# A change to a kernel

A Trainium2 kernel in raw Bass. Each change is traced through the code before it is run; then its result is given, and at the end why.

## The inputs

From the reference program:

~~~python
D_MODEL = 2048
BATCH = 1
SEQ = 512
DEPTH = 1
HG_HEADS = 8
HG_HEAD_DIM = 128
HG_WIDTH = HG_HEADS * HG_HEAD_DIM
ML_HEADS = 4
ML_QK_DIM = 128
ML_V_DIM = 256
ML_QK_WIDTH = ML_HEADS * ML_QK_DIM
ML_V_WIDTH = ML_HEADS * ML_V_DIM
ML_CONV = 4
CHUNK = 64
D_FF = 5632
FFN_CONV = 3
EPS = 1e-6
SPLIT_SIZES = (HG_WIDTH, HG_WIDTH, HG_WIDTH, HG_WIDTH, 2 * ML_QK_WIDTH, ML_V_WIDTH, ML_V_WIDTH, ML_HEADS, ML_HEADS, D_MODEL, D_MODEL)
IN_WIDTH = sum(SPLIT_SIZES)
FG_OFFSET = sum(SPLIT_SIZES[:8])
kernel_name = "hybrid_hgrn2_mlstm_convffn_block"
_drawn_inputs = setup_inputs
def setup_inputs(seed: int = 0) -> dict:
    key = jax.random.key(seed)
    ks = jax.random.split(key, 24)
    f32 = jnp.float32
    def nrm(k, shape, scale):
        return jax.random.normal(k, shape, f32) * scale
    def gains(k, shape):
        return 1.0 + nrm(k, shape, 0.05)
    b_in = nrm(ks[6], (DEPTH, IN_WIDTH), 0.02)
    b_in = b_in.at[:, FG_OFFSET:FG_OFFSET + ML_HEADS].add(jnp.linspace(3.0, 6.0, ML_HEADS, dtype=f32))
    return {
        "x": nrm(ks[0], (BATCH, SEQ, D_MODEL), 1.0),
        "norm_mix_pre": gains(ks[1], (DEPTH, D_MODEL)),
        "norm_mix_post": gains(ks[2], (DEPTH, D_MODEL)),
        "norm_ffn_pre": gains(ks[3], (DEPTH, D_MODEL)),
        "norm_ffn_post": gains(ks[4], (DEPTH, D_MODEL)),
        "w_in": nrm(ks[5], (DEPTH, D_MODEL, IN_WIDTH), D_MODEL ** -0.5),
        "b_in": b_in,
        "hg_lb_logits": nrm(ks[7], (DEPTH + 1, HG_WIDTH), 0.1),
        "hg_norm": gains(ks[8], (DEPTH, HG_WIDTH)),
        "ml_conv_w": nrm(ks[9], (DEPTH, ML_CONV, 2 * ML_QK_WIDTH), ML_CONV ** -0.5),
        "ml_conv_b": nrm(ks[10], (DEPTH, 2 * ML_QK_WIDTH), 0.02),
        "ml_norm": gains(ks[11], (DEPTH, ML_V_WIDTH)),
        "w_up_a": nrm(ks[12], (DEPTH, HG_WIDTH, D_MODEL), HG_WIDTH ** -0.5),
        "w_up_b": nrm(ks[13], (DEPTH, ML_V_WIDTH, D_MODEL), ML_V_WIDTH ** -0.5),
        "w_out": nrm(ks[14], (DEPTH, D_MODEL, D_MODEL), D_MODEL ** -0.5),
        "ffn_w_gate": nrm(ks[15], (DEPTH, D_MODEL, D_FF), D_MODEL ** -0.5),
        "ffn_w_up": nrm(ks[16], (DEPTH, D_MODEL, D_FF), D_MODEL ** -0.5),
        "ffn_conv_w": nrm(ks[17], (DEPTH, FFN_CONV, D_FF), FFN_CONV ** -0.5),
        "ffn_conv_b": nrm(ks[18], (DEPTH, D_FF), 0.02),
        "ffn_w_down": nrm(ks[19], (DEPTH, D_FF, D_MODEL), D_FF ** -0.5),
    }
def setup_inputs(seed=0):
    import zlib
    import numpy as np
    out = dict(_drawn_inputs(seed))
    spreads = {}
    factors = {'hg_lb_logits': 6.629, 'ml_conv_b': 6.63, 'ffn_conv_b': 4.901}
    for name, (base, spread) in spreads.items():
        noise = np.random.default_rng([zlib.crc32(name.encode()), seed]).standard_normal(out[name].shape)
        drawn = base * np.exp(spread * noise) if base else spread * noise
        out[name] = __import__('jax').numpy.asarray(drawn.astype(out[name].dtype))
    for name, factor in factors.items():
        out[name] = (out[name] * factor).astype(out[name].dtype)
    return out
~~~

## The kernel

This version passes the check below. Parts that the changes do not touch are left out, as marked.

~~~python
from contextlib import ExitStack
import concourse.bass as bass
from concourse import mybir
ALU = mybir.AluOpType
ACT = mybir.ActivationFunctionType
AX = mybir.AxisListType
F32 = mybir.dt.float32
F32R = mybir.dt.float32r
ds = bass.ds
P = 128
D = 2048
T = 512
# ... lines 13 to 19 left out
FG = 4
# ... lines 21 to 59 left out
FF_STEPS = FT // FG
LAST = FF_STEPS - 1
PAIRS = 4
HALF = KT // 2
# ... lines 64 to 66 left out
D1, D2, D3, D4, D5, D6, D7 = range(11, 18)
DOWN = 10
# ... lines 69 to 72 left out
HALF_TIME = [(2, G1), (2, G5), (2, G6), (2, G2), (2, G7), (2, G3), (0, D7), (2, G4), (1, D7),
             (3, G1), (3, G5), (3, G6), (3, G2), (3, G7), (3, G3), (0, D1), (3, G4), (1, D1)]
FIRST = OPENING + [(1, q) for q in (G6, G7, G3, G4)] + HALF_TIME
BOTH = [(0, G1), (0, G5), (0, G6), (0, G3), (0, D5), (0, G7), (0, D6), (0, G2), (1, D5), (0, G4), (1, D6), (0, D3),
        (1, G1), (1, D3), (1, G2), (0, D4), (1, G5), (1, G6), (0, D2), (1, G7), (1, G3), (1, D4), (1, G4), (1, D2)]
MIDDLE = BOTH + HALF_TIME
# ... lines 79 to 81 left out
DOWNS = [op for op in MIDDLE if op[1] > DOWN]
DOWN_X = len([op for op in BOTH if op[1] > DOWN])
# ... lines 84 to 96 left out
            ((3, A22),), ((0, B21Y), (0, B22X), (1, B11X)), ((0, B22Y), (2, A21), (0, B11X)), ((1, B11Y), (0, B12X)),
            ((2, A11), (3, A12)), ((1, B12Y),), ((0, B11Y), (1, B22Y), (1, B21Y), (3, A21)), ((0, B12Y), (1, A12), (1, B22X)))
LANDINGS_FIRST = (((2, A22),), ((0, A11), (1, A21), (1, B12X)), ((1, A11), (2, A12)), ((0, A12), (1, A22), (3, A11)),
                  ((0, A22), (3, A22)), ((0, B22X), (1, B11X)), ((2, A21), (0, B11X)), ((0, B12X),),
                  ((2, A11), (3, A12)), ((0, A21),), ((3, A21),), ((1, A12), (1, B22X)))
CELL_AFTER = {(0, S1): (-1, 3, G2), (0, S2): (-1, 3, G4), (0, S4): (-1, 1, D1), (0, LO1): (-1, 3, G6),
              (0, V2): (0, 0, G5), (0, LO6): (0, 0, G3), (1, V2): (0, 0, G6),
              (1, LO1): (0, 1, D5), (1, LO2): (0, 0, D3), (1, S1): (0, 0, G4), (1, S2): (0, 1, D6), (1, S4): (0, 1, G1),
              (2, S1): (0, 1, D4), (2, S2): (0, 1, G4), (2, S4): (0, 1, G3),
              (3, LO1): (0, 0, D7), (3, S2): (0, 2, G3), (3, S4): (0, 1, D7)}
CELL_AFTER_FIRST = {(1, S1): (0, 0, G3), (1, S2): (0, 0, G2), (1, S4): (0, 0, G7), (2, S1): (0, 0, G4)}
CELL_AFTER_FINAL = {(3, LO1): (0, 0, D2), (3, S1): (0, 1, G6), (3, S4): (0, 2, G1)}
SUMS = ((0, S1), (0, S3), (0, S2), (0, S4), (0, V1), (0, V2), (1, V1), (1, V2), (0, V4), (1, S1), (1, S2), (1, S4), (1, S3), (1, V4),
        (2, S1), (2, S2), (2, S4), (2, S3), (0, V3), (1, V3), (3, S1), (3, S2), (3, S4), (3, S3))
SUMS_FIRST = ((0, S1), (0, S2), (0, S4), (0, S3), (1, S1), (1, S2), (1, S4), (1, S3),
              (2, S1), (2, S3), (2, S2), (2, S4)) + SUMS[18:]
SUMS_AT = {0: ((0, S4),), 1: ((0, V1),), 2: ((0, V2),), 5: ((1, V1),), 6: ((1, V2),), 12: ((0, V4),),
           13: ((1, S1),), 14: ((1, S2),), 15: ((1, S4),), 16: ((1, S3),), 18: ((1, V4),), 22: ((2, S1),), 23: ((2, S2),),
           24: ((2, S4),), 25: ((2, S3),), 26: ((0, V3),), 29: ((1, V3),), 31: ((3, S1),), 32: ((3, S2),), 33: ((3, S4),),
           34: ((3, S3),), 37: ((4, S1),), 40: ((4, S3),), 41: ((4, S2),)}
SUMS_AT_FIRST = {12: ((2, S1),), 13: ((2, S3), (2, S2)), 14: ((2, S4),)}
SUMS_AT_FINAL = {29: ((3, S1),), 30: ((3, S2),), 31: ((3, S4),), 32: ((3, S3),)}
ACT_ORDER = (D5, D6, D3, D4, D2, D7, D1)
ACT_SUMS = (S1, S2, S4, S3)
ACT_SUM_AT = {0: S1, 1: S2, 3: S4, 27: S3}
# ... lines 122 to 130 stand in the diff
OPENING_BANKS = (4, 6, 5, 7, 6, 6, 4, 4, 4)
HALVES = ((0, 1), (2, 3))
OUT_HALVES = ((2, (0, 1), 0), (3, (0, 1), 2), (2, (2, 3), 4), (3, (2, 3), 2))
OUT_AT = {(block, n): 8 + 2 * k + s for k, (block, tiles, _) in enumerate(OUT_HALVES) for s, n in enumerate(tiles)}
OUT_BANK = {(block, n): bank + s for block, tiles, bank in OUT_HALVES for s, n in enumerate(tiles)}
PB = 0
PB_GATES = 56
PLB = 88
PHG = 104
PML = 112
PCB = 120
PCW = 128
PFB = 160
PFW0 = 204
PFW1 = 256
def build(nc, x, norm_mix_pre, norm_mix_post, norm_ffn_pre, norm_ffn_post, w_in, b_in, hg_lb_logits, hg_norm,
          ml_conv_w, ml_conv_b, ml_norm, w_up_a, w_up_b, w_out, ffn_w_gate, ffn_w_up, ffn_conv_w, ffn_conv_b,
          ffn_w_down, out):
    x_d = x.rearrange("b t d -> (b t) d")
    out_d = out.rearrange("b t d -> (b t) d")
    def ktiles(w):
        return w.rearrange("l (j p) n -> p (l j) n", p=P)
    w_in_d, w_out_d, w_gate_d, w_up_d, w_down_d = map(ktiles, (w_in, w_out, ffn_w_gate, ffn_w_up, ffn_w_down))
    up_a_d, up_b_d = ktiles(w_up_a), ktiles(w_up_b)
    def row_on_all(v, a, n):
        return v[0:1, a:a + n].broadcast_to([P, n])
    gates_d = nc.dram_tensor("merge_gates", (2, KT, P, T), F32).ap()
# ... lines 158 to 164 stand in the diff
        def sem(name):
            return ctx.enter_context(nc.semaphore(name))
        small = sb("small", [P, 264])
        m_prev = sb("m_prev", [ML_H, TT + 1])
        ident = sb("ident", [P, P])
        here = nc.sbuf_base
        sb("to_line", [P, (-here % LINE) // 4])
        assert nc.sbuf_base % LINE == 0
        with ExitStack() as over:
            h_both = over.enter_context(nc.sbuf_tensor("h", [P, 2, KT, T], F32R))
            h_hi, h_lo = h_both[:, 0, :, :], h_both[:, 1, :, :]
        with ExitStack() as over:
            hl_flat = over.enter_context(nc.sbuf_tensor("hl", [P, 2 * KT * T], F32R))
        h_rows = sb("h_rows", [P, 2 * KT * T])
        with ExitStack() as over:
            raw = over.enter_context(nc.sbuf_tensor("raw", [P, RING, U], F32))
            w_hi, w_lo = (over.enter_context(nc.sbuf_tensor(n, [P, RING, U], F32R)) for n in ("w_hi", "w_lo"))
        with ExitStack() as over:
            cells = over.enter_context(nc.sbuf_tensor("cells", [P, 12, HALF * P], F32))
        with ExitStack() as over:
            cell_parts = over.enter_context(nc.sbuf_tensor("cell_parts", [P, 12, HALF * P], F32R))
        quads = sb("quads", [P, 6, HALF * P])
        with ExitStack() as over:
            op_ring = over.enter_context(nc.sbuf_tensor("op_ring", [P, 3, 2, HALF * P], F32R))
        sum_ring = sb("sum_ring", [P, 3, 2, HALF * P])
# ... lines 190 to 276 left out
        D2_ = D // 2
        LEFT, RIGHT = slice(0, D2_), slice(D2_, D)
        rows_t3 = ar(32, 2 * D2_).rearrange("p (n d) -> p n d", n=2)
        Q = HALF * P
        op_hi, op_lo = ([op_ring[:, s, part, :] for s in range(3)] + [op_3[:, part * Q:(part + 1) * Q]] for part in range(2))
        op_sum = [sum_ring[:, s, 1, :] for s in range(3)] + [ar(68, Q)]
        SUM1, SUM2 = quads[:, 5, :], quads[:, 4, :]
        places = [cells[:, s, :] for s in range(12)] + [ar(60 + 4 * s, Q) for s in range(3)]
        places_parts = [cell_parts[:, s, :] for s in range(12)] + [more_parts[:, s * Q:(s + 1) * Q] for s in range(3)]
        cell_rows, cell_lo = ([t[s] for s in PLACES] for t in (places, places_parts))
        hi_cells = [places_parts[s] for s in HI_PLACES]
        early_rows, early_lo = ({q: t[:, 12288 + Q * k:12288 + Q * (k + 1)] for k, q in enumerate((G1, G2))} for t in (h_rows, hl_flat))
        tail_raw, tail_lo, tail_hi = ([t[:, q * Q:(q + 1) * Q] for t in ts for q in range(4)] for ts in (
            (h_rows[:, 0:4096], ar(16, 4096)), (hl_flat[:, 0:4096], h_t2), (h_t1, hl_flat[:, 4096:8192])))
        act_rows = ar(48, 6 * T).rearrange("p (r n t) -> p r n t", r=6, n=2)
        act_lo = act_rows_parts[:, :].rearrange("p (r n t) -> p r n t", r=6, n=2)
        act_hi = act_parts[:, :].rearrange("p (s n t) -> p s n t", s=2, n=2)
        AR11, AR21, AR12, AR22, AR5, AR6 = range(6)
        ACT_ROW = {D5: AR21, D6: AR5, D3: AR6, D4: AR22, D2: AR12, D7: AR5, D1: AR6}
        ACT_HI = {D5: 0, D6: 1, D3: 0, D4: 1, D2: 0, D7: 1, D1: 0}
        a0 = 72 * KB
        ff_pad = arena[:, a0:a0 + 2 * (T + 2)].rearrange("p (s t) -> p s t", s=2)
        a0 += 2 * (T + 2)
        ff_x = arena[:, a0:a0 + 3 * T].rearrange("p (s t) -> p s t", s=3)
        X1, X2, X3 = range(3)
        a0 += 3 * T
# ... lines 303 to 313 stand in the diff
        x1_last = cells[:, 2:4, :].rearrange("p s d -> p (s d)")
        z_gain = cells[:, 8:10, :].rearrange("p s d -> p (s d)")
        z_junk = stage[:, 0, :]
        z_last = [cell_rows[(1, 2)[d // 2]][:, 512 * (d % 2):512 * (d % 2) + 512] for d in range(4)]
        lb = small[:, 0:8]
        omlb = small[:, 8:16]
        lb_t = small[:, 16:40]
        gbias = small[:, 72:73]
        cols = small[:, 128:176].rearrange("p (n k c) -> p n k c", n=TT, k=3)
        ss = small[:, 176:192]
        ms = small[:, 192:200]
        rstd = small[:, 200:208]
        neg_half = small[:, 208:216]
        dec = small[:, 216:232].rearrange("p (h c) -> p h c", c=2)
        den = small[:, 232:240]
        ones_col = small[:, 240:242]
        decm = small[:, 250:254]
        ss2 = small[:, 260:264]
        ps = ctx.enter_context(nc.psum_tensor("ps", [P, 8, 512], F32))
        def bank2(b, h):
            return ps[:, b:b + 2, :].rearrange("p b c -> p (b c)").rearrange("p (h c) -> p h c", h=h)
        hT_, hA_, hO_ = bank2(0, HG_H), bank2(2, HG_H), bank2(4, HG_H)
        mX = [ps[:, h, 0:ML_AUG] for h in range(ML_H)]
        HALF_V = ML_D // 2
        mN = [[(ps[:, 4 + h, 0:ML_AUG], slice(0, ML_AUG))] for h in range(2)]
        mN += [[(ps[:, 6, HALF_V * h:HALF_V * (h + 1)], slice(0, HALF_V)),
# ... lines 340 to 383 left out
        read_back = [sem(f"read_back{s}") for s in range(4)]
# ... lines 385 to 392 left out
        y_gate_loaded, y_hi, y_lo = sem("y_gate_loaded"), sem("y_hi"), sem("y_lo")
        qk_conv_done, qk_ready = sem("qk_conv_done"), sem("qk_ready")
        rows_exp, cols_turned, rows_ready = (sem(n) for n in ("rows_exp", "cols_turned", "rows_ready"))
        ml_keys_ready, ml_scores_done, ml_exponents, ml_weights_ready, ml_weights_masked, ml_scores_ready, ml_queries_ready, ml_weighted_keys = (sem(n) for n in ("ml_keys_ready", "ml_scores_done", "ml_exponents", "ml_weights_ready", "ml_weights_masked", "ml_scores_ready", "ml_queries_ready", "ml_weighted_keys"))
        ml_out_done, ml_new_state = (sem(n) for n in ("ml_out_done", "ml_new_state"))
        ml_h_low, ml_h_ready, ml_squares, ml_ms_ready, ml_rstd_ready, ml_normed, ml_out_turned, ml_out_kept = (sem(n) for n in ("ml_h_low", "ml_h_ready", "ml_squares", "ml_ms_ready", "ml_rstd_ready", "ml_normed", "ml_out_turned", "ml_out_kept"))
        mg_used = sem("mg_used")
        up_evac = sem("up_evac")
        m_ready, m_hi, m_lo = sem("m_ready"), sem("m_hi"), sem("m_lo")
        o_tok_done = sem("o_tok_done")
        o_evac = sem("o_evac")
        o_sq = sem("o_sq")
        x2_loaded = sem("x2_loaded")
        wg_loaded, wg_split, mem_zero, decay_kept, hg_sums = (sem(n) for n in ("wg_loaded", "wg_split", "mem_zero", "decay_kept", "hg_sums"))
        mix_ms_ready, mix_rstd_ready, x1_ready = (sem(n) for n in ("mix_ms_ready", "mix_rstd_ready", "x1_ready"))
        g_post_loaded = sem("g_post_loaded")
        turned2, th_rest = sem("turned2"), sem("th_rest")
        neg_ready = sem("neg_ready")
        cell_landed = quad_landed + raw_loaded + [tile_stored[2], x_loaded[0], tile_stored[3], x_loaded[1]]
        loads_before = [IN_PAIRS] * 4 + [0] * 2 + [(U_OUT + NU_OUT) // RING] * 2 + [tiles_stored(2) // 16 + 1, TT // 2] * 2
        ff_tap, ff_chain, ff_conv, ff_gelu, ff_mul = (sem(n) for n in ("ff_tap", "ff_chain", "ff_conv", "ff_gelu", "ff_mul"))
        act_summed, act_hi_ready, act_lo_ready = sem("act_summed"), sem("act_hi_ready"), sem("act_lo_ready")
        dn_evac, tail_done, down_evac = sem("dn_evac"), sem("tail_done"), sem("down_evac")
        acc_added = [sem(f"acc_added{n}") for n in range(STAGES)]
        acc_joined = sem("acc_joined")
# ... lines 418 to 423 stand in the diff
                engine.wait_ge(signal, count)
        def opening(i, p):
            return isinstance(i, int) and (i, p) == (0, 0)
        def early(i, x, q):
            return isinstance(i, int) and (i, x) == (0, 1) and q in (G1, G2)
        def ops_before(i):
            return IN_OPS if isinstance(i, int) and i == 0 else IN_OPS + OPS * i - LATE
        def sequence(i):
            if isinstance(i, int):
                return FIRST if i == 0 else FINAL if i == LAST else MIDDLE
            return MIDDLE
        def at_op(i, pos):
            n = len(sequence(i))
            return (i, pos) if pos < n else (i + 1, pos - n)
        def done(i, x, q):
            return ops_before(i) + sequence(i).index((x, q)) + 1
        def pair_before(i, p):
            return (i, p - 1) if p else (i - 1, 3)
        def hi_slot(i, pos):
            return (pos + 1) % 3 if isinstance(i, int) and i == 0 else pos % 3
        def later_by(i):
            return LATE if isinstance(i, int) and i == 0 else 0
        def cell_of(i, key):
            if isinstance(i, int) and i == 0 and key in CELLS_OPENING:
                return CELLS_OPENING[key]
            return CELLS_FINAL[key] if isinstance(i, int) and i == LAST and key in CELLS_FINAL else CELLS[key]
# ... lines 450 to 455 left out
        def summed(i, key):
            if isinstance(i, int) and i in (0, LAST):
# ... lines 458 to 460 left out
        def cell_free(engine, i, key):
# ... lines 462 to 465 left out
            after = CELL_AFTER_FIRST if ints and i == 0 else CELL_AFTER_FINAL if ints and i == LAST else {}
# ... lines 467 to 476 left out
            return IN_PARTS + 3 * (PAIRS * i + p) + order.index(q) + 1
        def folded(i, p, q):
            order = FOLD_OPENING if opening(i, p) else FOLD_ORDER[p]
            return IN_FOLDS + 4 * (PAIRS * i + p) + order.index(q) + 1
        def tile_ends(i, p):
            return G2 if p == 0 and not opening(i, p) else G3
        def bank_of(p, q):
            return {G5: 6, G3: 6, G2: 7}.get(q, 4 + p % 2)
        def source_of(x, q):
            return (x, {G1: A11, G2: A12, G4: A22, G5: S1, G6: S2, G3: S4, G7: A21,
                        D5: B12Y, D6: V2, D3: B22Y, D4: V2, D2: B21Y, D7: B22X, D1: B11X}[q])
        def sum_of(x, q):
            return (x, {G5: S1, G6: S2, G3: S4, G7: S3, D5: V1, D6: V2, D4: V4, D7: V3}[q])
        def lo_of(i, x, q):
            if q == G1 and not early(i, x, q):
                return (x, LO1)
            if q == G2 and (x == 1 and not early(i, x, q) or opening(i, x)):
                return (x, LO2)
            return (x, LO6) if q == D6 else None
        def down_index(i, b, q):
            return len(DOWNS) * i - DOWN_X + DOWNS.index((b, q))
        def act_index(i, q):
            return 7 * i - 5 + ACT_ORDER.index(q) + 1
        def act_sum_index(i, s):
            return 4 * i - 3 + ACT_SUMS.index(s) + 1
# ... lines 502 to 508 stand in the diff
        LAST_COLS = ((0, 1), (1, 3), (3, 4))
        TILE_BANKS = ((0, 2, 6, 4), (1, 3, 7, 5))
        @block.sync
        def _(sp):
            def load(u, s, src):
                sp.wait_ge(lo_ready, u + 1)
                j, n = src.shape[1], src.shape[2]
                sp.dma_start(raw[:, s, :].rearrange("p (j n) -> p j n", j=j), src).then_inc(raw_loaded[s], 16)
                assert j * n == U
            def columns(first, units, w, c0, width=P):
                with sp.Fori(0, units // 2) as i:
                    for s in range(2):
                        load(first + 2 * i + s, s, w[:, :, ds(c0 + width * (2 * i + s), width)])
            def blocks(first, n, w, c0):
                with sp.Fori(0, n) as i:
                    for q in range(4):
                        load(first + 4 * i + q, q % 2, w[:, 4 * q:4 * q + 4, ds(c0 + 512 * i, 512)])
            def load_x(t):
                sp.wait_ge(xn_ready, t + 1)
                sp.dma_start(n_x[:, t % 2, :], x_d[t * P:(t + 1) * P, :]).then_inc(x_loaded[t % 2], 16)
            def load_i(i, q):
                load(U_I + 4 * i + q, q % 2, w_in_d[:, 4 * q:4 * q + 4, C_I + 512 * i:C_I + 512 * i + 512])
            sp.dma_start(gain_rows[0:P:32, :], norm_mix_pre.rearrange("l (r c) -> (l r) c", r=4)).then_inc(gain_loaded, 16)
            sp.dma_start(n_x[:, 0, 0:D // 2], x_d[0:P, 0:D // 2]).then_inc(x_first, 16)
            sp.dma_start(n_x[:, 0, D // 2:D], x_d[0:P, D // 2:D]).then_inc(x_loaded[0], 16)
# ... lines 534 to 542 left out
            def load_in_quads(r):
                g, pair = group_of(r)
                c = GROUP_COLUMNS[g] + 2 * P * pair
                for part, n, k, sums, lo in ((A22, 1, 1, 1, P4), (A11, 0, 0, 3, P1), (A21, 1, 0, 3, None), (A12, 0, 1, 4, P2)):
# ... lines 547 to 552 left out
                    src = w_in_d[:, HALF * k:HALF * (k + 1), c + P * n:c + P * n + P]
                    sp.dma_start(quads[:, part, :].rearrange("p (j n) -> p j n", j=HALF), src).then_inc(quad_landed[part], 16)
# ... lines 555 to 567 left out
            sp.dma_start(f_all, proj_d[W_F, :, :, :].rearrange("m p t -> p m t")).then_inc(read_back[0], 16)
# ... lines 569 to 571 left out
            sp.dma_start(q_all, proj_d[W_Q, :, :, :].rearrange("m p t -> p m t")).then_inc(read_back[1], 16)
# ... lines 573 to 575 left out
            sp.dma_start(v_hg, v_d.rearrange("n p c -> p n c")).then_inc(read_back[2], 16)
# ... lines 577 to 588 left out
            def load_quad(i, p, part):
                w = w_gate_d if p % 2 == 0 else w_up_d
                n, k = {A22: (1, 1), A21: (1, 0), A11: (0, 0), A12: (0, 1)}[part]
                src = w[:, HALF * k:HALF * (k + 1), (FG * i + 2 * (p // 2) + n) * P:(FG * i + 2 * (p // 2) + n + 1) * P]
                sem_, count = landed(i, (p, part))
                sp.dma_start(cell_rows[cell_of(i, (p, part))].rearrange("p (j n) -> p j n", j=HALF), src).then_inc(sem_, 16)
            def load_down(i, b, part):
# ... lines 596 to 598 left out
                src = w_down_d[:, f:f + 2, c:c + 512]
                sem_, count = landed(i, (b, part))
                sp.dma_start(cell_rows[CELLS[b, part]].rearrange("p (j n) -> p j n", j=2), src).then_inc(sem_, 16)
# ... lines 602 to 619 left out
            for k, q in enumerate((G1, G2)):
                sp.dma_start(early_rows[q].rearrange("p (j n) -> p j n", j=HALF), w_up_d[:, HALF * k:HALF * (k + 1), 0:P])\
                    .then_inc(read_back[3], 16)
            store_x1(3)
            def step_loads(i):
                later, last = i > 0, i == LAST
                if later:
# ... lines 627 to 632 left out
                    after_op(i, 0, D5)
# ... lines 634 to 636 left out
                    after_op(i, 0, D6)
# ... lines 638 to 640 left out
                    after_op(i, 1, D3)
# ... lines 642 to 657 left out
                if later:
                    after_op(i, 0, D4)
# ... lines 660 to 666 left out
                if not last:
                    after_op(i, 1, G6)
                    load_down(i, 0, B12X)
                    if later:
                        after_op(i, 0, D2)
# ... lines 672 to 677 left out
                if later:
                    after_op(i, 1, D2)
# ... lines 680 to 691 left out
                after_op(i, 2, G2)
                load_quad(i + 1, 0, A11)
                after_op(i, 2, G7)
                load_down(i, 0, B11X)
                after_sum(i, 1, V3)
                load_quad(i + 1, 0, A21)
                after_op(i, 2, G4)
                load_quad(i + 1, 0, A22)
                after_op(i, 3, G1)
                load_down(i, 1, B11X)
                after_sum(i, 3, S3)
                load_quad(i + 1, 0, A12)
                after_op(i, 3, G5)
                load_down(i + 1, 1, B11Y)
                after_op(i, 3, G7)
                load_down(i + 1, 0, B11Y)
                after_op(i, 3, G3)
                load_down(i + 1, 0, B12Y)
                after_op(i, 0, D1)
                load_down(i + 1, 0, B22Y)
            for i in range(FF_STEPS):
                step_loads(i)
            def gone(p, q):
                sp.wait_ge(op_done, done(LAST, p, q))
            def fetch_tail(group, d):
# ... lines 717 to 746 stand in the diff
            for k, (a, b) in enumerate(LAST_COLS):
                sp.wait_ge(fin_done_dve, b)
                sp.dma_start(out_d[3 * P:, 512 * a:512 * b], acc[3][:, 512 * a:512 * b]).then_inc(out_stored, 16)
            sp.wait_ge(out_stored, 16 * 3)
            for n in range(STAGES):
                sp.wait_ge(acc_added[n], all_added(n) + 16)
        @block.tensor
        def _(pe):
            pe.sem_inc(unit_done, RING)
            pe.sem_inc(turned, 8)
            for credit in (hg_scores_done, hg_out_done, ml_scores_done):
                pe.sem_inc(credit, 1)
            def split_ready(u, part):
                if part == 0:
                    pe.wait_ge(hi_ready, u + 1)
                else:
                    pe.wait_ge(lo_ready, u + 1 + RING)
            def cm_unit(u, n, s, b0=6, k_hi=h_hi, k_lo=h_lo):
                pe.wait_ge(cm_evac, n + 1)
                w = [t[:, s, :].rearrange("p (j n) -> p j n", j=KT) for t in (w_hi, w_lo)]
                split_ready(u, 0)
                for k in (k_hi, k_lo):
                    for j in range(KT):
                        pe.matmul(ps[:, b0 + s, :], w[0][:, j, :], k[:, j, :], start=(k is k_hi and j == 0), stop=False)
                split_ready(u, 1)
# ... lines 772 to 939 left out
            for i in range(TT):
# ... lines 941 to 956 left out
                if i == 0:
                    pe.wait_ge(read_back[2], 16)
# ... lines 959 to 1068 left out
            def turn_pieces(r):
# ... lines 1070 to 1076 left out
                if q in (G1, G2):
                    pe.wait_ge(xn_ready, 2 + TT + n + 1)
                    rows = x_rows[:, n, LEFT if q == G1 else RIGHT]
                elif q == G5:
                    pe.wait_ge(xn_left, 2 + n + 1)
                    rows = x_rows[:, 2 + n, LEFT]
                elif q == G3:
                    pe.wait_ge(xn_ready, 2 + TT + 2 + n + 1)
                    rows = x_rows[:, 2 + n, RIGHT]
                elif q == G6:
                    pe.wait_ge(h_summed, T_OPS + 2 + 2 * n)
                    rows = x_rows[:, n, LEFT]
# ... lines 1089 to 1091 left out
                else:
                    pe.wait_ge(h_summed, T_OPS + 5 + n)
                    rows = x_rows[:, n, RIGHT]
# ... lines 1095 to 1134 left out
            def times_h(i, x, q, pos, bank, between=None, middle=None):
                o = ops_before(i) + pos
                src, apart = source_of(x, q), lo_of(i, x, q)
                part_hi = hi_cells[hi_slot(i, pos)].rearrange("p (j n) -> p j n", j=HALF)
                part_lo = early_lo[q] if early(i, x, q) else cell_lo[cell_of(i, src if apart is None else apart)]
# ... lines 1140 to 1185 left out
            def down(i, b, q, pos):
                o, m = ops_before(i) + pos, down_index(i, b, q)
                bank = 2 * (DOWNS.index((b, q)) % 2)
# ... lines 1189 to 1194 left out
                past(pe, dn_evac, 2 * (m - 1))
# ... lines 1196 to 1250 left out
            with pe.Fori(1, LAST) as i:
                ff_step(i)
            ff_step(LAST)
# ... lines 1254 to 1267 left out
            TAIL_OPS = ops_before(LAST) + len(FINAL)
            pe.wait_ge(dn_evac, 2 * len(DOWNS) * LAST)
            pe.wait_ge(act_lo_ready, ACT_END + 1)
            for d in range(4):
# ... lines 1272 to 1274 left out
                elif d == 3:
                    pe.wait_ge(halves_added, folded(LAST, 3, G4))
# ... lines 1277 to 1291 left out
        def _(act):
# ... lines 1293 to 1379 left out
            def tile_steps(g, m):
                steps = (2, 1, 2, 1, 2, 1)
                return 8 * sum(steps[:g]) + steps[g] * m
# ... lines 1383 to 1453 left out
            act.wait_ge(read_back[0], 16)
# ... lines 1455 to 1600 left out
            def hi(i, pos):
# ... lines 1602 to 1608 left out
                if early(i, x, q):
                    act.wait_ge(read_back[3], 32)
                elif q in (G1, G2, G4, D1, D2, D3):
# ... lines 1612 to 1625 left out
                cols = slice(TH, T) if q == G4 else slice(0, T)
                act.copy(to[:, cols], ps[:, bank, cols]).then_inc(product_copied, 1)
            def first_tap(i, p, n):
                t = FG * i + 2 * (p // 2) + n
                act.wait_ge(halves_added, folded(i, p, G4 if n else tile_ends(i, p)))
                if isinstance(i, int) and i == 0:
                    act.wait_ge(turned2, len(TURNS))
                else:
                    act.wait_ge(op_done, done(i, 1, D5 if p == 0 else D2))
                act.activation(act_rows[:, p:p + 2, n, :], ff_pad[:, n, 2:2 + T].rearrange("p (h t) -> p h t", h=2), ACT.Identity,
                               scale=prm[:, ds(PFW1 + FT + t, 1)], bias=prm[:, ds(PFB + t, 1)]).then_inc(ff_tap, 1)
            def gelu(i, p, n):
                act.wait_ge(ff_conv, FG * i + 2 * (p // 2) + n + 1)
                act.activation(act_rows[:, p:p + 2, n, :], act_rows[:, p:p + 2, n, :], ACT.Gelu_apprx_tanh).then_inc(ff_gelu, 1)
            def rows_hi(i, q):
                if q in (D5, D6, D3, D7):
                    act.wait_ge(act_summed, act_sum_index(i, {D5: S1, D6: S2, D3: S4, D7: S3}[q]))
                else:
                    act.wait_ge(ff_mul, FG * i + (2 if q == D1 else 0))
                if q in (D5, D6):
                    act.wait_ge(op_done, done(i - 1, 1, D1 if q == D5 else D7))
                elif q in (D3, D4, D2) or not (isinstance(i, int) and i == 0):
                    act.wait_ge(op_done, done(i, 1, {D3: D5, D4: D6, D2: D3, D7: D4, D1: D2}[q]))
                source = {D7: AR5, D1: AR11}.get(q, ACT_ROW[q])
                act.copy(act_hi[:, ACT_HI[q], :, :], act_rows[:, source, :, :]).then_inc(act_hi_ready, 1)
            def down_copy(i, b, q):
# ... lines 1652 to 1659 stand in the diff
                if k + 2 < len(ops) or ops is not FINAL:
                    hi(i, k + 2)
                x, q = ops[k - 1] if k else (None, None)
                if q in (G1, G5, G6, G4) and not opening(i, x):
                    keep_product(i, x, q, bank_of(x, q))
                elif k and q > DOWN:
                    down_copy(i, x, q)
                if k > 1 and ops[k - 2] in ((0, tile_ends(i, 0)), (2, tile_ends(i, 2))):
                    first_tap(i, ops[k - 2][0], 0)
                elif k > 1 and ops[k - 2] in ((0, G4), (2, G4)) and not opening(i, ops[k - 2][0]):
                    first_tap(i, ops[k - 2][0], 1)
                if at_ in ACT_HI_AT and (ops is MIDDLE or at_ < len(BOTH)) or ops is FIRST and at_ in (28, 35):
                    rows_hi(i, ACT_HI_AT[at_])
                if k > 3 and ops[k - 4] in ((0, tile_ends(i, 0)), (2, tile_ends(i, 2))):
                    gelu(i, ops[k - 4][0], 0)
                elif k > 3 and ops[k - 4] in ((0, G4), (2, G4)):
                    gelu(i, ops[k - 4][0], 1)
            def tail_rows_hi(f):
                if f == 0:
                    act.wait_ge(ff_mul, FG * LAST + 2)
                    act.wait_ge(op_done, done(LAST, 1, D3))
                    act.copy(act_lo[:, AR5:AR6 + 1, :, :], act_rows[:, AR11:AR21 + 1, :, :]).then_inc(act_hi_ready, 1)
                else:
                    n = f - 2
                    act.wait_ge(ff_mul, FG * LAST + f + 1)
                    act.wait_ge(op_done, done(LAST, 1, D2))
                    act.copy(act_hi[:, :, n, :], act_rows[:, AR12:AR22 + 1, n, :]).then_inc(act_hi_ready, 1)
            def tail_part_hi(group, d):
                act.wait_ge(*tail_landed(group, d))
                act.wait_ge(op_done, done(LAST, 3, G2 if group else G5))
# ... lines 1690 to 1763 left out
            with act.Fori(1, LAST) as i:
                down_copy(i - 1, 1, D1)
                for k in range(OPS):
                    interval(i, k)
            down_copy(LAST - 1, 1, D1)
            for k in range(len(FINAL) + 1):
                interval(LAST, k)
# ... lines 1771 to 1781 left out
            def final_square(n, d):
# ... lines 1783 to 1787 left out
                act.activation(z_junk, acc[n][:, 512 * d:512 * d + 512], ACT.Square,
                               accum_out=ss[:, 4 * n + d:4 * n + d + 1]).then_inc(fin_squares, 1)
            def final_scale(n):
                act.wait_ge(fin_rstd_ready, n + 1)
                act.wait_ge(fin_gain_dve, (7, 8, 12)[n])
                act.activation(acc[n], acc[n], ACT.Copy, scale=rstd[:, n:n + 1]).then_inc(fin_scaled, 1)
# ... lines 1794 to 1804 left out
        def _(pool):
# ... lines 1806 to 1822 left out
            for t in range(TT):
# ... lines 1824 to 1826 left out
                if t in (1, 2):
                    for tile, r0, src in rows[:6] if t == 1 else rows[6:]:
                        pool.dma_start(prow[r0:r0 + src.shape[0], tile, :], src).then_inc(prm_loaded, 16)
# ... lines 1830 to 1881 left out
            with pool.Fori(0, 4) as i:
                for s in range(2):
                    pool.wait_ge(mg_used, 2 * i + s + 1)
                    for g in range(2):
                        pool.dma_start(m_gates[:, s, g, :, :], gates_d[g, ds(2 * (2 * i + s), 2), :, :]
                                       .rearrange("d p t -> p d t")).then_inc(tile_loaded[s], 16)
            pool.wait_ge(mg_used, 2 + 8)
            pool.wait_ge(m_lo, 1 + KT)
            pool.dma_start(g_post, row_on_all(norm_mix_post, 0, D)).then_inc(g_post_loaded, 16)
            for n in range(TT):
                pool.wait_ge(o_evac, 4 + 2 * n + 1)
                pool.dma_start(x_rows[:, n, :], x_d[n * P:(n + 1) * P, :]).then_inc(x2_loaded, 16)
            pool.dma_start(g_pre2, row_on_all(norm_ffn_pre, 0, D)).then_inc(x2_loaded, 16)
            def row_power(what, n):
                if what == "mix":
                    pool.wait_ge(mix_ms_ready, n + 1)
                    power(1, n).then_inc(mix_rstd_ready, 1)
                else:
                    pool.wait_ge(ms_ready, 1 + TT + n + 1)
                    power(1, 4 + n).then_inc(rstd_ready, 1)
            for what, n in (("mix", 0), ("mix", 1), ("x1", 0), ("x1", 1), ("mix", 2), ("mix", 3), ("x1", 2), ("x1", 3)):
                row_power(what, n)
            pool.wait_ge(o_evac, 4 + 16)
            pool.memset(ff_pad[:, :, 0:2], 0.0).then_inc(consts, 1)
            def add_product(i, b, q):
                m = DOWNS.index((b, q))
# ... lines 1908 to 1922 stand in the diff
                pool.dma_start(out_d[n * P:(n + 1) * P, :], acc[n], accum_op=ALU.add).then_inc(acc_added[n], 16)
            def final_power(n):
                pool.wait_ge(fin_ms_ready, n + 1)
                power(1, n).then_inc(fin_rstd_ready, 1)
            final_power(0)
            final_power(1)
            final_add(0)
            final_add(1)
            final_power(2)
            final_add(2)
            final_power(3)
        @block.vector
        def _(dve):
            for s_, n in ((lo_ready, RING), (xn_ready, 2), (h_lo_ready, 4), (tok_evac, 4), (ms_ready, 1), (hg_ms_ready, 1),
                          (y_lo, 1), (qk_conv_done, 1), (ml_ms_ready, 1), (ml_h_ready, 1), (mg_used, 2), (up_evac, 2), (halves_added, FOLDS),
                          ):
                dve.sem_inc(s_, n)
            def split_lo(u, rnd, s):
                dve.wait_ge(hi_ready, u + 1)
                dve.tensor_tensor(w_lo[:, s, :], raw[:, s, :], f32(w_hi[:, s, :]), ALU.subtract).then_inc(lo_ready, 1)
            made = [0]
            def then(ins):
                made[0] += 1
                ins.then_inc(dve_step, 1)
                dve.wait_ge(dve_step, made[0])
# ... lines 1948 to 1951 left out
            def row_scale(t, src, gain, to, a):
                dve.wait_ge(rstd_ready, t + 1)
                dve.scalar_tensor_tensor(out=to, in0=src, scalar=rstd[:, a:a + 1], in1=gain, op0=ALU.mult,
# ... lines 1955 to 2119 left out
            def in_fold_of(r, n, t, x, y):
                s = 2 * (r % 2) + n
                past(dve, tile_stored[s], 16 * (r // 2))
# ... lines 2123 to 2186 left out
            def hg_queries(i):
# ... lines 2188 to 2190 left out
                if i == 0:
                    dve.wait_ge(read_back[1], 16)
# ... lines 2193 to 2498 left out
            def rows_sum(i, s):
# ... lines 2500 to 2504 left out
                if s in (S2, S4):
                    dve.wait_ge(op_done, done(i - 1, 1, D7 if s == S2 else D1))
                elif s == S3 and not (isinstance(i, int) and i == 0):
                    dve.wait_ge(op_done, done(i, 1, D6))
                dve.tensor_tensor(act_rows[:, to, :, :], act_rows[:, a, :, :], act_rows[:, b, :, :],
                                  ALU.add if s == S1 else ALU.subtract).then_inc(act_summed, 1)
            def rows_lo(i, q):
                dve.wait_ge(act_hi_ready, act_index(i, q))
                if q == D1 and not (isinstance(i, int) and i == 0):
                    dve.wait_ge(op_done, done(i, 1, D3))
                source = AR11 if q == D1 else ACT_ROW[q]
# ... lines 2516 to 2571 left out
            def t3_rows(n):
                dve.wait_ge(xn_ready, 2 + TT + 4)
                dve.wait_ge(xn_left, 2 + 2)
                dve.tensor_tensor(rows_t3[:, n, :], x_rows[:, 2 + n, RIGHT], x_rows[:, 2 + n, LEFT], ALU.subtract).then_inc(h_summed, 1)
            def t2_rows(n):
                dve.wait_ge(h_summed, T_OPS + 1 + 2 * n)
                dve.wait_ge(turned2, 2)
                dve.tensor_tensor(x_rows[:, n, LEFT], rows_t3[:, n, :], x_rows[:, n, LEFT], ALU.add).then_inc(h_summed, 1)
            def t4_rows(n):
                dve.wait_ge(h_summed, T_OPS + 2 + 2 * n)
                dve.wait_ge(turned2, 4)
                dve.tensor_tensor(x_rows[:, n, RIGHT], x_rows[:, n, RIGHT], x_rows[:, n, LEFT], ALU.subtract).then_inc(h_summed, 1)
            weight_sum(0, (0, S1))
            weight_sum(0, (0, S2))
            x1_scale_half(2, LEFT, xn_left)
            x1_ms(3)
            lo(0, 2)
            x1_scale_half(3, LEFT, xn_left)
            x1_scale_half(2, RIGHT, xn_ready)
            weight_sum(0, (0, S4))
            x1_scale_half(3, RIGHT, xn_ready)
# ... lines 2593 to 2623 left out
            with dve.Fori(1, LAST) as i:
# ... lines 2625 to 2634 left out
            def tail_part_lo(group, d):
                s = 4 * group + d
                dve.wait_ge(op_hi_ready, ops_before(LAST) + len(FINAL) + s + 1)
# ... lines 2638 to 2640 left out
            def join_first(n):
                e, p5 = joined_parts[n]
                dve.wait_ge(read_back[n], 16 + 16 * 6)
                join(acc[n][:, RIGHT], e)
                dve.wait_ge(acc_joined, 2 * n + 1)
                join(acc[n][:, RIGHT], p5)
            def join_second(n, part):
                e, p5 = joined_parts[n]
                if part == 0:
                    join(acc[2 + n][:, RIGHT], e)
                elif part == 1:
                    dve.wait_ge(acc_joined, 4 + 3 * n + 1)
                    join(acc[2 + n][:, LEFT], acc[2 + n][:, RIGHT])
                else:
                    join(acc[2 + n][:, RIGHT], p5)
            for k in range(len(FINAL) + 1):
                interval(LAST, k)
# ... lines 2658 to 2669 left out
            def down_tile(n, d):
# ... lines 2671 to 2673 left out
                part = acc[n][:, 512 * d:512 * d + 512]
                dve.tensor_tensor(part, part, ps[:, TILE_BANKS[n % 2][d], :], ALU.add).then_inc(down_evac, 1)
            def gain_dve(n, d, to=None):
                dve.wait_ge(fin_squares, 2 * d + n + 1 if n < 2 else 4 * n + d + 1)
                part = acc[n][:, 512 * d:512 * d + 512]
# ... lines 2679 to 2684 left out
            def last_gain(d):
                dve.wait_ge(acc_joined, 10)
                dve.wait_ge(down_evac, 12 + d + 1)
                dve.tensor_tensor(z_last[d], acc[3][:, 512 * d:512 * d + 512], z_gain[:, 512 * d:512 * d + 512], ALU.mult)\
                    .then_inc(fin_gain_dve, 1)
            def last_rows():
                dve.wait_ge(fin_rstd_ready, 3 + 1)
                dve.wait_ge(fin_gain_dve, 16)
                dve.wait_ge(read_back[3], 48)
                for d in range(4):
                    cols = slice(512 * d, 512 * d + 512)
                    dve.scalar_tensor_tensor(out=acc[3][:, cols], in0=z_last[d], scalar=rstd[:, 3:4],
# ... lines 2697 to 2732 left out
def kernel(**inputs):
# ... lines 2734 to 2738 left out
    for name in _INS:
        a = np.ascontiguousarray(inputs[name])
        arrays[f"in_{name}"] = a
        args.append(nc.dram_tensor(f"in_{name}", a.shape, mybir.dt.from_np(a.dtype), kind="ExternalInput").ap())
    args.append(nc.dram_tensor("out", _OUT_SHAPE, F32, kind="ExternalOutput").ap())
# ... lines 2744 to 2746 left out
~~~

## The check

Each version is built for the chip and then run in the instruction-level simulator with its race detector on. The run must end, and the outputs must be finite and agree with the reference within bounds. A version can fail by a data race, a semaphore race, a deadlock, NaN or inf, wrong values, a read of memory that it has not written, or a refusal by the build. The simulator fills memory that was never written with NaN and refuses most reads of bytes that still belong to an earlier tile.

## Change 1, to the kernel above

~~~diff
--- before.py
+++ after.py
@@ -122,9 +122,6 @@
 ACT_HI_AT = {1: D5, 2: D6, 9: D3, 11: D4, 14: D2, 28: D7, 35: D1}
 ACT_LO_AT = {2: D5, 4: D6, 9: D3, 13: D4, 16: D2, 28: D7, 36: D1}
 STAGES = 3
-C11, E, C12, C21, C22, C5 = range(6)
-SUMS_OF = {D1: (C11, E), D2: (C11,), D6: (E,), D3: (C12,), D4: (C21,), D7: (C22,), D5: (C5,)}
-OPENED_BY = {C11: (0, D1), E: (0, D1), C22: (0, D7), C12: (1, D3), C21: (1, D4), C5: (1, D5)}
 TURNS = (G1, G1, G2, G2, G5, G5, G3, G3, G6, G6, G7, G7, G4, G4)
 TURN_BANKS = (0, 6, 4, 0, 2, 0, 2, 0, 2, 0, 2, 0, 2, 0)
 TURN_AFTER = (None, None, None, 0, None, 3, 4, 5, 6, 7, 8, 9, 10, 11)
@@ -158,7 +155,7 @@
     proj_d = nc.dram_tensor("projections", (W_GA, 8, P, T), F32).ap()
     v_d = nc.dram_tensor("hg_values", (TT, P, HG_W), F32).ap()
     x1_d = nc.dram_tensor("x1_rows", (P, D), F32).ap()
-    products_d = nc.dram_tensor("down_products", (6, 2, P, 2, 512), F32).ap()
+    products_d = nc.dram_tensor("down_products", (7, 2, P, 2, 512), F32).ap()
     with ExitStack() as ctx:
         def sb(name, shape, dt=F32):
             return ctx.enter_context(nc.sbuf_tensor(name, shape, dt))
@@ -303,11 +300,7 @@
         stage = arena[:, a0:a0 + STAGES * T].rearrange("p (s t) -> p s t", s=STAGES)
         a0 += STAGES * T
         assert a0 == 88 * KB + 4 and a0 + 4 * KB <= ARENA
-        def adds(s, slots):
-            return sum(len(SUMS_OF[DOWNS[u // 2][1]]) for u in slots if u % STAGES == s)
-        STAGE_STEP = [adds(s, range(2 * len(DOWNS))) for s in range(STAGES)]
-        STAGE_FIRST = [adds(s, range(2 * DOWN_X, 2 * len(DOWNS))) for s in range(STAGES)]
-        STAGE_FINAL = [adds(s, range(2 * DOWN_X)) for s in range(STAGES)]
+        STAGE_FIRST, STAGE_STEP, JOIN_USES = (3, 2, 3), (10, 9, 9), (3, 3, 2)
         acc = [h_rows[:, 12288 + D * n:12288 + D * (n + 1)] for n in range(2)] + [h_rows[:, 8192 + D * n:8192 + D * (n + 1)] for n in range(2)]
         JOIN_CELLS = ((2, 6), (0, 7))
         joined_parts = [[cell_rows[c] for c in JOIN_CELLS[n]] for n in range(2)]
@@ -418,6 +411,7 @@
         z_gain_loaded = sem("z_gain_loaded")
         fin_squares, fin_ms_ready, fin_rstd_ready, fin_gain_dve, fin_done_dve, out_stored = (sem(n) for n in ("fin_squares", "fin_ms_ready", "fin_rstd_ready", "fin_gain_dve", "fin_done_dve", "out_stored"))
         fin_scaled = sem("fin_scaled")
+        products_joined = sem("products_joined")
         block = ctx.enter_context(nc.Block())
         def past(engine, signal, count):
             if not isinstance(count, int) or count > 0:
@@ -502,7 +496,7 @@
         ACT_END = 7 * LAST
         TAIL_SIGNALS = ((0, 2), (1, 3), (2, 3), (5, 1), (6, 2), (7, 1), (9, 1), (11, 2))
         def all_added(s):
-            return 16 * (STAGE_FIRST[s] + STAGE_STEP[s] * (LAST - 1) + STAGE_FINAL[s])
+            return 16 * (STAGE_FIRST[s] + STAGE_STEP[s] * (LAST - 1) + (7, 7, 6)[s])
         def tail_landed(group, d):
             c, loads = TAIL_SIGNALS[4 * group + d]
             return cell_landed[c], 16 * (loads_before[c] + len(LANDINGS_FIRST[c]) + len(LANDINGS[c]) * (LAST - 1) + loads + 1)
@@ -717,30 +711,32 @@
                 src = w_down_d[:, FG * LAST + 2 * group:FG * LAST + 2 * group + 2, 512 * d:512 * d + 512]
                 sp.dma_start(tail_raw[4 * group + d].rearrange("p (j n) -> p j n", j=2), src).then_inc(tail_landed(group, d)[0], 16)
             def product_back(n, q, to):
-                sp.dma_start(to, products_d[q, n, :, :, :].rearrange("p b c -> p (b c)")).then_inc(read_back[n], 16)
+                sp.dma_start(to, products_d[q - D1, n, :, :, :].rearrange("p b c -> p (b c)")).then_inc(read_back[n], 16)
             gone(2, G7)
             for s in range(STAGES):
                 sp.wait_ge(acc_added[s], all_added(s))
-            product_back(0, E, joined_parts[0][0])
-            product_back(0, C5, joined_parts[0][1])
+            sp.wait_ge(products_joined, 32)
+            product_back(0, D6, joined_parts[0][0])
+            product_back(0, D5, joined_parts[0][1])
             gone(2, G4)
-            product_back(1, E, joined_parts[1][0])
+            product_back(1, D6, joined_parts[1][0])
             gone(3, G1)
             for d in range(4):
                 fetch_tail(0, d)
             gone(3, G5)
-            product_back(1, C5, joined_parts[1][1])
+            product_back(1, D5, joined_parts[1][1])
             gone(3, G6)
             for d in range(4):
                 fetch_tail(1, d)
             gone(3, G7)
+            sp.wait_ge(products_joined, 64)
             for n in range(2):
-                product_back(n, C11, acc[n][:, LEFT])
-                product_back(n, C12, acc[n][:, RIGHT])
+                product_back(n, D2, acc[n][:, LEFT])
+                product_back(n, D3, acc[n][:, RIGHT])
             gone(3, G3)
             for n in range(2):
-                product_back(n, C21, acc[2 + n][:, LEFT])
-                product_back(n, C22, acc[2 + n][:, RIGHT])
+                product_back(n, D4, acc[2 + n][:, LEFT])
+                product_back(n, D7, acc[2 + n][:, RIGHT])
             gone(3, G4)
             sp.dma_start(z_gain, row_on_all(norm_ffn_post, 0, D)).then_inc(z_gain_loaded, 16)
             sp.dma_start(x1_last, x1_d).then_inc(read_back[3], 16)
@@ -1652,8 +1648,8 @@
                 m = DOWNS.index((b, q))
                 act.wait_ge(op_done, done(i, b, q))
                 for n in range(2):
-                    s = (2 * m + n) % STAGES
-                    past(act, acc_added[s], 16 * (STAGE_FIRST[s] + STAGE_STEP[s] * (i - 1) + adds(s, range(2 * m + n))))
+                    use, s = (2 * m + n) // STAGES, (2 * m + n) % STAGES
+                    past(act, acc_added[s], 16 * (STAGE_FIRST[s] + STAGE_STEP[s] * (i - 1) + use))
                     act.copy(stage[:, s, :], ps[:, 2 * (m % 2) + n, :]).then_inc(dn_evac, 1)
             def interval(i, k):
                 ops, at_ = sequence(i), k + later_by(i)
@@ -1908,15 +1904,24 @@
                 for n in range(2):
                     s = (2 * m + n) % STAGES
                     pool.wait_ge(dn_evac, 2 * down_index(i, b, q) + n + 1)
-                    for a in SUMS_OF[q]:
-                        dst, src = products_d[a, n, :, b, :], stage[:, s, :]
-                        if (i, q) == OPENED_BY[a]:
-                            pool.dma_start(dst, src).then_inc(acc_added[s], 16)
-                        else:
-                            pool.dma_start(dst, src, accum_op=ALU.add).then_inc(acc_added[s], 16)
+                    dst, src = products_d[q - D1, n, :, b, :], stage[:, s, :]
+                    if i == (0 if q in (D1, D7) else 1):
+                        pool.dma_start(dst, src).then_inc(acc_added[s], 16)
+                    else:
+                        pool.dma_start(dst, src, accum_op=ALU.add).then_inc(acc_added[s], 16)
+            def join_products(q):
+                for s in range(STAGES):
+                    pool.wait_ge(acc_added[s], all_added(s) if q == D2 else
+                                 16 * (STAGE_FIRST[s] + STAGE_STEP[s] * (LAST - 1) + JOIN_USES[s]))
+                for n in range(2):
+                    dst, src = products_d[q - D1, n, :, :, :], products_d[0, n, :, :, :]
+                    pool.dma_start(dst, src, accum_op=ALU.add).then_inc(products_joined, 16)
             for i in range(FF_STEPS):
                 for b, q in DOWNS[DOWN_X if i == 0 else 0:DOWN_X if i == LAST else len(DOWNS)]:
+                    if (i, b, q) == (LAST, 1, D2):
+                        join_products(D6)
                     add_product(i, b, q)
+            join_products(D2)
             def final_add(n):
                 pool.wait_ge(fin_scaled, n + 1)
                 pool.wait_ge(tile_stored[n], tiles_stored(n) + 16)
~~~

### Trace

1. The diff, hunk by hunk:
   - Constants: `C11..C5`, `SUMS_OF` and `OPENED_BY` are removed.
   - `products_d`: the first dim grows from 6 to 7.
   - Stage counts: the derived numbers become `STAGE_FIRST, STAGE_STEP, JOIN_USES = (3, 2, 3), (10, 9, 9), (3, 3, 2)`.
   - Semaphores: `products_joined` is new.
   - `all_added` takes `(7, 7, 6)` for the last step.
   - Sync: `product_back` indexes `q - D1`, reads D6/D5/D2/D3/D4/D7, and gains waits `products_joined` 32 and 64.
   - Scalar: `down_copy` counts by `use`.
   - GpSimd: `add_product` sends one DMA per slot. `join_products(D6)` is issued before `(LAST, 1, D2)`, and `join_products(D2)` after the loop.

2. Stage constants. `DOWNS`, taken from `BOTH`, is 0D5, 0D6, 1D5, 1D6, 0D3, 1D3, 0D4, 0D2, 1D4, 1D2 (`DOWN_X` = 10). `HALF_TIME` adds 0D7, 1D7, 0D1, 1D1. That is 14 ops, or slots 0..27.
   - Full step: stage 0 has 0,3..27 = 10; stage 1 has 9; stage 2 has 9.
   - First step, slots 20..27: stage 0 has 21,24,27 = 3; stage 1 has 22,25 = 2; stage 2 has 20,23,26 = 3.
   - Last step, slots 0..19: 7, 7, 6.

   Every typed number matches the count.

3. Does `use` equal the earlier uses of the same stage? For slot u, the smaller slots with the same residue number u // 3.
   - First trip, i = 0: u=21 gives 3-10+7 = 0, u=22 gives 2-9+7 = 0, u=20 gives 3-9+6 = 0. `past` skips these; u=24 waits for 16.
   - Middle trip, i = 1: u=0 waits 16*3, which is all of the first step.
   - Last step: u=19 (stage 1) waits 16*(2 + 9*(LAST-1) + 6), the six slots 1..16.

   The staging reuse is exact, with one increment of 16 per slot matching the single DMA per slot.

4. Initialisation of each product. For i = 0 only D7 and D1 run, both b, both n, and `i == (0 if q in (D1, D7) else 1)` makes them plain writes. D5, D6, D3, D4 and D2 first run at i = 1, also plain. Each (q, n, b) region is therefore written before it is accumulated. `q - D1` spans 0..6, inside the new 7.

5. Can two accumulates into one region overlap? `add_product` touches a region once per step, always from the same slot number and thus the same stage. The act copy of the next step waits `acc_added[s]` through the earlier use, and `pool.wait_ge(dn_evac, ...)` follows that copy. The later accumulate is issued after the earlier one's full count, so the lost-update hazard is closed.

6. Algebra. Before: C11 = D1+D2, E = D1+D6, the rest single. After: D6 += D1 and D2 += D1, with both joins reading region 0 and leaving it unchanged. The readers map E→D6, C5→D5, C11→D2, C12→D3, C21→D4, C22→D7. Each `read_back[n]` still receives six loads, matching `16 + 16 * 6`. The values agree if the joins are complete.

7. Inputs of `join_products(D6)`. `JOIN_USES` (3,3,2) covers slots 0..7 of the last step: 0,3,6 / 1,4,7 / 2,5. These are m = 0..3, so both D6 ops are included. D1 last accumulates in step LAST-1, covered by `STAGE_STEP[s] * (LAST - 1)`. Could a later slot's partial increments satisfy this wait? Slot 9's copy waits until slot 6's DMA has given all 16, and likewise on the other stages, so only one DMA per `acc_added[s]` is ever in flight. The wait is sound.

8. Inputs of `join_products(D2)`: it waits `all_added(s)` for all three stages, which includes slots 14, 15, 18 and 19. Its read of D1 beside the D6 join's read of D1 is read with read. The destinations are distinct.

9. Operand legality. The joins are DRAM to DRAM, fp32, same shape [128, 2, 512], issued from GpSimd, where the Trainium skill's DMA page places accumulating DMAs. Source and destination do not overlap and each destination element is named once. Nothing printed refuses it.

10. Deadlock? Pool's first join wait needs only staging DMAs already issued before it. Its second needs `(LAST, 1, D2)`, issued just before. SP's waits on `products_joined` need 32 and then 64, and four joins give 4 x 16 = 64. Pool waits on nothing from SP between them, so no cycle appears.

11. Which increments can meet `sp.wait_ge(products_joined, 32)`? It is meant to cover D6 n=0 and D6 n=1. Pool's sequence is:
    - D6 n=0 (+16) and D6 n=1 (+16).
    - `add_product(LAST, 1, D2)`, waiting on `dn_evac`.
    - `join_products(D2)`, waiting on `acc_added[s]` at `all_added(s)`.
    - D2 n=0 (+16) and D2 n=1 (+16), on the same `products_joined`.

    Does anything make pool wait for `products_joined` >= 32 before the D2 pair? No such line is in the added code. Does `all_added` imply it? `acc_added` counts only the staging DMAs; the D6 joins do not increment it, so full staging counts say nothing about them.

12. Does queue order close this? All four joins go out on GpSimd's queue. The skill's DMA page says that two DMAs through the same engine are not ordered by completion and nothing orders DMAs across the 16 engines, and that two DMAs in flight sharing a semaphore can let a wait pass early. Each join moves 128*1024*4 = 512 KiB.

13. Does SP order it from its own side? SP waits `gone(2, G7)` and `all_added(s)`, then 32. Pool's D2 joins become eligible on that same `all_added`, before or while SP sits in the 32 wait. Nothing makes pool wait for SP there. If the wait passes early, `product_back(0, D6, ...)` reads region 5 while the join is rewriting it. The second wait, 64, is the total of all four and is sound.

14. Contrast with nearby signals: `read_back[0]` and `read_back[1]` are waited at their six-load total, the two early rows at 32 with both loads issued, and `acc_added` keeps one staging DMA per stage in flight. The intermediate threshold on `products_joined` is neither a total nor kept to one DMA in flight. The left-out lines of other engines do not carry `products_joined`, because the diff shows every use of the new name.

15. Weighing: constants, slot arithmetic, initialisation, algebra and liveness hold. The remaining risk is the increment of `products_joined` by the D2 joins against SP's wait for 32. It is a matter of ordering rather than of measured timing, so the race detector should report a semaphore race first. The main doubt is whether the detector treats DMAs of one GpSimd queue as completing in order, in which case the version would pass.

Verdict before the run: it fails with a semaphore race (chance of passing: 36 in 100).

### Result

The version was refused by the build.

~~~text
AssertionError: dma_start(accum_op=add): each DMA descriptor would accumulate 8192 source elements, over the DGE compute engine's limit of 2048 (NEURON_ISA_TPB_DMA_MAX_CCE_ELEMENT); on TRN2 such a descriptor aborts, hangs or returns wrong sums. Pass max_dma_last_dim=8192 (bytes) or smaller to split the rows.
  line 2749, in kernel: build(nc, *args)
  line 1800, in build: @block.gpsimd
  line 1922, in _: join_products(D6)
  line 1918, in join_products: pool.dma_start(dst, src, accum_op=ALU.add).then_inc(products_joined, 16)
~~~

## Trying a fix

The build refuses the first `join_products(D6)` DMA: a descriptor would accumulate 8192 elements, against a limit of 2048. Source and destination are both whole `[P, 2, 512]` blocks of `products_d`, contiguous in DRAM: 128 * 2 * 512 = 131072 elements, and over 16 engines that is 8192 each, the message's number. `add_product` moves rows of 512 from `stage`. The new joins set this off; step 9 missed the limit. The repair must cut the runs to 2048 fp32 elements, 8192 bytes; the argument the message names does so in both joins and keeps 16 per DMA. Steps 11 to 13 also leave a doubt: what orders the D2 pair's increments after the D6 pair's, which the wait for 32 counts. So GpSimd also waits for 32 before `join_products(D2)`.

~~~diff
--- before.py
+++ after.py
@@ -1916,5 +1916,5 @@
                 for n in range(2):
                     dst, src = products_d[q - D1, n, :, :, :], products_d[0, n, :, :, :]
-                    pool.dma_start(dst, src, accum_op=ALU.add).then_inc(products_joined, 16)
+                    pool.dma_start(dst, src, accum_op=ALU.add, max_dma_last_dim=8192).then_inc(products_joined, 16)
             for i in range(FF_STEPS):
                 for b, q in DOWNS[DOWN_X if i == 0 else 0:DOWN_X if i == LAST else len(DOWNS)]:
@@ -1922,4 +1922,5 @@
                         join_products(D6)
                     add_product(i, b, q)
+            pool.wait_ge(products_joined, 32)
             join_products(D2)
             def final_add(n):
~~~

Runs of 2048 elements stand exactly at the limit, and the four joins still give 64. The new wait counts only the D6 pair, issued earlier on the same engine, so it adds no cycle, and it orders the D2 increments after those that sync's wait for 32 counts. The risks are that the split keeps longer runs than expected, or that a race in left-out lines appears once the build succeeds. Both look small. Chance of passing: 85 in 100.

The patched version passed the check.

The run confirms that splitting the joins with `max_dma_last_dim=8192` satisfies the build and leaves correct values; the patched version was not run on a chip. That cures the fault. The runs do not show the need of the wait for 32 before `join_products(D2)`. The printed code shows no other place to mend.

## Why change 1 failed

One descriptor of an accumulating DMA may carry at most 2048 elements; the Trainium skill's DMA page gives this as the CCE maximum on trn2. The sixteenfold cut of the merged run is inferred, since no printed line shows it. The accumulates of the kernel before the change stayed inside the limit: fixing `b` left runs of 512, and `final_add` sends `acc[n]` in rows of D = 2048, exactly the maximum.

On a chip. The build refuses this version, so no program exists and nothing reaches a chip.

The trace in hindsight. Step 9 went wrong: "Nothing printed refuses it." It checked dtype, shape, engine, overlap and repeated elements, but never the size of an accumulating descriptor. The operands of `join_products` index away only `q` and `n`, which called for that comparison.

Steps 11 to 13 and 15 ranked a semaphore race first. The build stopped before simulation, and the patched version adds a wait for 32 on GpSimd, so neither run tests that prediction.

The counts in steps 2, 3 and 7 recount correctly.

To carry over. When a change adds or reshapes an accumulating DMA, work out the contiguous runs on both sides and the elements each descriptor could carry, and compare them with the CCE limit of 2048.
